# A change to a kernel

A Trainium2 kernel in raw Bass. Each change is traced through the code before it is run; then its result is given, and at the end why.

## The inputs

From the reference program:

~~~python
D_MODEL = 1024
BATCH = 1
SEQ = 512
DEPTH = 2
GRID_W = 64
N_HEADS = 16
N_KV_HEADS = 4
HEAD_DIM = D_MODEL // N_HEADS
GROUP = N_HEADS // N_KV_HEADS
Q_BLOCK = 128
ROPE_THETA = 10000.0
ATTN_QKV = N_HEADS * HEAD_DIM + 2 * N_KV_HEADS * HEAD_DIM
GLA_HEADS = 4
GLA_DK = D_MODEL // 2 // GLA_HEADS
GLA_DV = D_MODEL // GLA_HEADS
GLA_QK = GLA_HEADS * GLA_DK
GLA_V = GLA_HEADS * GLA_DV
GATE_RANK = 16
GATE_TAU = 16.0
GLA_CHUNK = 64
GLA_IN = 2 * GLA_QK + 2 * GLA_V + 2 * GATE_RANK
D_FF = 4 * D_MODEL
N_MIXERS = 2
N_ATTN = (DEPTH + 1) // 2
N_GLA = DEPTH // 2
EPS = 1e-6
DEPTH_2 = 1
CHUNK = 64
HEAD_DIM_2 = 64
A_HEADS = 4
A_LEFT_CHUNKS = 8
A_MAX_REL = 128
B_HEADS = 4
C_HEADS = 4
IDX_HEADS = 4
IDX_DIM = 64
TOPK_MAX = 256
N_BRANCH = 3
MIX_W = 256
D_FF_2 = 2816
CONV_W = 3
NEG = -1e30
N_IN = sum(COL_SIZES)
_drawn_inputs = setup_inputs
def setup_inputs(seed=0):
    out = dict(first_inputs(seed))
    for name, value in second_inputs(seed + 1).items():
        if name != "x":
            out[name + "_2"] = value
    return out
def setup_inputs(seed=0):
    import zlib
    import numpy as np
    out = dict(_drawn_inputs(seed))
    spreads = {}
    factors = {'attn_q_norm': 5.477,
     'attn_k_norm': 5.869,
     'b_ada_2': 2.711,
     'b_gate_2': 27.701,
     'rel_table_2': 4.588,
     'conv_b_2': 8.0,
     'gla_b_gate': 2.755}
    for name, (base, spread) in spreads.items():
        noise = np.random.default_rng([zlib.crc32(name.encode()), seed]).standard_normal(out[name].shape)
        drawn = base * np.exp(spread * noise) if base else spread * noise
        out[name] = __import__('jax').numpy.asarray(drawn.astype(out[name].dtype))
    for name, factor in factors.items():
        out[name] = (out[name] * factor).astype(out[name].dtype)
    return out
~~~

## The kernel

This version passes the check below. Parts that the changes do not touch are left out, as marked.

~~~python
from contextlib import ExitStack
import numpy as np
import concourse.bass as bass
import concourse.mybir as mybir
F32 = mybir.dt.float32
F32R = mybir.dt.float32r
ALU = mybir.AluOpType
ACT = mybir.ActivationFunctionType
AX = mybir.AxisListType.X
P = 128
S = 512
D = 1024
KT = D // P
TT = S // P
EPS = 1e-6
NEG = -1e30
TAKEN = -3e38
HD = 64
D_FF = 4096
MLP_UNITS = D_FF // 256
GLA_H = 4
GLA_DK = 128
GLA_DV = 256
CH = 64
NCH = S // CH
TOPK = 128
D_FF2 = 2816
FFN_UNITS = D_FF2 // 256
TAPS = 3
N_QKV, N_PROJ, N_MLP, N_GLA, N_MIX, N_GATE = 6, 4, 2 * MLP_UNITS, 13, 10, 16
N_FFN = 3 * FFN_UNITS
B_QKV = 0
B_WO0 = B_QKV + N_QKV
B_MLP0 = B_WO0 + N_PROJ
B_GLA = B_MLP0 + N_MLP
B_WO1 = B_GLA + N_GLA
B_MLP1 = B_WO1 + N_PROJ
B_MIX = B_MLP1 + N_MLP
B_GATE = B_MIX + N_MIX
B_WOUT = B_GATE + N_GATE
B_FFN = B_WOUT + N_PROJ
N_BLOCKS = B_FFN + N_FFN
N_ADA = 6 * D // 256
HALF_ADA = N_ADA // 2
PRM = {}
# ... lines 46 to 51 left out
N_PRM = _at
IDENT, HALVES, ROT_A, ROT_B, CAUSAL, ADMIT = (P * i for i in range(6))
RESET = 6 * P
N_CON = RESET + S
def build(nc, xT_d, wb_d, ada_d, prm_d, con_d, rope_d, gup_d, rel_d, sel_d, out_d, upto=99):
    with ExitStack() as ctx:
        def sb(name, shape, dt=F32, scope=ctx):
            return scope.enter_context(nc.sbuf_tensor(name, shape, dt))
        def sem(name):
            return ctx.enter_context(nc.semaphore(name))
# ... lines 62 to 76 left out
        ps = ctx.enter_context(nc.psum_tensor("ps", [P, 8, S], F32))
        trow = sq[:].rearrange("p a (b s) -> p (a b) s", s=S)
        def pc(name, i=0, n=1):
            return prm[:, PRM[name] + i:PRM[name] + i + n]
        def mat(at):
            return con[:, at:at + P]
        def scoped(specs):
            with ExitStack() as scope:
                return {n: sb(n, s, d, scope) for n, s, d in specs}
# ... lines 86 to 142 left out
        y = ff["y"]
        x_in = [sem(f"x_in{c}") for c in range(4)]
        prm_in, con_in, rope_in, rope2_in, gup_in = map(sem, ("prm_in", "con_in", "rope_in", "rope2_in", "gup_in"))
        ones_set, ident_set = sem("ones_set"), sem("ident_set")
        w_in = [sem("w_in0"), sem("w_in1")]
        hi_done, split_done = sem("hi_done"), sem("split_done")
        block_done = sem("block_done")
        n_sq, n_ssq, n_std = sem("n_sq"), sem("n_ssq"), sem("n_std")
        n_row, n_hi, n_app = sem("n_row"), sem("n_hi"), sem("n_app")
        chain = sem("dve_chain")
        achain = sem("act_chain")
        out_st = sem("out_st")
        links = {"d": 0, "a": 0}
        def link(dve, ins):
            links["d"] += 1
            ins.then_inc(chain, 1)
            dve.wait_ge(chain, links["d"])
        def alink(act, ins):
            links["a"] += 1
            ins.then_inc(achain, 1)
            act.wait_ge(achain, links["a"])
        def split_hi(act, b, slot):
            act.wait_ge(w_in[slot], _land(b, slot))
            if not (isinstance(b, int) and b < 2):
                act.wait_ge(block_done, b - 1)
            act.activation(w_hi[:, slot], w_raw[:, slot], ACT.Copy).then_inc(hi_done, 1)
        def _land(b, slot):
            return 16 * (b // 2 + 1) if isinstance(b, int) else (b - slot) * 8 + 16
        def split_lo(dve, b, slot):
            dve.wait_ge(hi_done, b + 1)
            dve.tensor_tensor(w_lo[:, slot], w_raw[:, slot], w_hi[:, slot].bitcast(F32), ALU.subtract).then_inc(split_done, 1)
        def quarter_hi(act, b, slot, i):
            if i == 0:
                act.wait_ge(w_in[slot], _land(b, slot))
                act.wait_ge(block_done, b - 1)
            w = slice(512 * i, 512 * i + 512)
            ins = act.activation(w_hi[:, slot, w], w_raw[:, slot, w], ACT.Copy)
            if i == 3:
                ins.then_inc(hi_done, 1)
        def quarter_lo(dve, b, slot, i):
            if i == 0:
                dve.wait_ge(hi_done, b + 1)
            w = slice(512 * i, 512 * i + 512)
            ins = dve.tensor_tensor(w_lo[:, slot, w], w_raw[:, slot, w], w_hi[:, slot, w].bitcast(F32), ALU.subtract)
            if i == 3:
                ins.then_inc(split_done, 1)
        def next_hi(act, b, slot):
            if not (isinstance(b, int) and b >= N_BLOCKS):
                split_hi(act, b, slot)
        def next_lo(dve, b, slot):
            if not (isinstance(b, int) and b >= N_BLOCKS):
                split_lo(dve, b, slot)
        def three(pe, out, w, h, start, stop):
            pe.matmul(out, w[0], h[0], start=start, stop=False)
            pe.matmul(out, w[0], h[1], start=False, stop=False)
            return pe.matmul(out, w[1], h[0], start=False, stop=stop)
        def wtile(slot, at):
            return w_hi[:, slot, at:at + P], w_lo[:, slot, at:at + P]
        def pe_block(pe, b, slot, hh, pair, rows=None, ntiles=2, each=None, tiles=range(KT)):
            pe.wait_ge(split_done, b + 1)
            for k in tiles:
                if rows is not None:
                    pe.wait_ge(n_app, rows + k + 1)
                if each is not None:
                    each(k)
                for n in range(ntiles):
                    last = three(pe, ps[:, 2 * pair + n, :], wtile(slot, k * 256 + n * P),
                                 (hh[0][:, k, :], hh[1][:, k, :]), k == 0, k == KT - 1)
            return last.then_inc(block_done, 1) if KT - 1 in tiles else last
        def pe_token_block(pe, b, slot, pair, width=256, count=True, after=None):
            pe.wait_ge(split_done, b + 1)
            for t in range(TT):
                out = ps[:, 2 * pair + t // 2, (t % 2) * 256:(t % 2) * 256 + width]
                for k in range(KT):
# ... lines 217 to 220 left out
                    last = pe.matmul(out, h_hi[:, k, rows], w_lo[:, slot, w], start=False, stop=k == KT - 1)
                if after is not None and t < TT - 1:
                    after(t)
            return last.then_inc(block_done, 1) if count else last
        def pair_(i):
            return ps[:, 2 * i:2 * i + 2, :]
        HH = (h_hi, h_lo)
        def squares(n):
            return ff["f_c"] if n == 7 else sq
        def act_square(act, n, j, src):
            if j >= 2:
                act.wait_ge(n_ssq, 4 * n + j - 1)
            elif n in (5, 7):
                act.wait_ge(n_app, 8 * (n - 1))
            elif n > 0:
                act.wait_ge(n_app, 8 * n)
            act.activation(squares(n)[:, j % 2].rearrange("p (a s) -> p a s", a=2), src[:, 2 * j:2 * j + 2, :], ACT.Square).then_inc(n_sq, 1)
        def pe_ssq(pe, n, j, bank):
            pe.wait_ge(n_sq, 4 * n + j + 1)
            for i in range(2):
                last = pe.matmul(ps[:, bank, :], ones[:], squares(n)[:, j % 2, i * S:(i + 1) * S],
                                 start=(j == 0 and i == 0), stop=(j == 3 and i == 1))
            last.then_inc(n_ssq, 1)
        def act_std(act, n, bank):
            act.wait_ge(n_ssq, 4 * n + 4)
            alink(act, act.activation(rstd[:], ps[:, bank, :], ACT.Ln, bias=pc("eps"), scale=1.0 / D))
            act.activation(rstd[:], rstd[:], ACT.Exp, scale=-0.5).then_inc(n_std, 1)
        def dve_rstd(dve, n):
            dve.wait_ge(n_std, n + 1)
        def act_norm_h(act, n, m, bank, shift=None):
            act_std(act, n, bank)
            for k in range(KT):
                act.wait_ge(n_row, 8 * m + k + 1)
                if shift is None:
                    act.activation(h_hi[:, k, :], trow[:, k % 4], ACT.Copy).then_inc(n_hi, 1)
                else:
                    act.activation(h_hi[:, k, :], trow[:, k % 4], ACT.Identity, bias=shift[:, k:k + 1]).then_inc(n_hi, 1)
        def dve_norm_h(dve, n, m, gain, shift=None):
            dve_rstd(dve, n)
            for k in range(KT + 2):
                if k < KT:
                    if k >= 4:
                        dve.wait_ge(n_app, 8 * n + k - 3)
                    dve.scalar_tensor_tensor(out=trow[:, k % 4], in0=x[:, k, :], scalar=gain[:, k:k + 1], in1=rstd[:],
                                             op0=ALU.mult, op1=ALU.mult).then_inc(n_row, 1)
                if k >= 2:
                    i = k - 2
                    dve.wait_ge(n_hi, 8 * m + i + 1)
                    dve.wait_ge(n_row, 8 * m + i + 1)
                    hi = h_hi[:, i, :].bitcast(F32)
                    if shift is None:
                        dve.tensor_tensor(h_lo[:, i, :], trow[:, i % 4], hi, ALU.subtract).then_inc(n_app, 1)
                    else:
                        dve.scalar_tensor_tensor(out=h_lo[:, i, :], in0=trow[:, i % 4], scalar=shift[:, i:i + 1], in1=hi,
                                                 op0=ALU.add, op1=ALU.subtract).then_inc(n_app, 1)
        def dve_norm_x(dve, n, gain):
            dve_rstd(dve, n)
            for k in range(KT):
                dve.scalar_tensor_tensor(out=x[:, k, :], in0=x[:, k, :], scalar=gain[:, k:k + 1], in1=rstd[:],
                                         op0=ALU.mult, op1=ALU.mult).then_inc(n_app, 1)
        def dve_norm_add(dve, n, gain):
            dve_rstd(dve, n)
            for k in range(KT + 1):
                if k < KT:
                    if k >= 4:
                        dve.wait_ge(n_app, 8 * n + k - 3)
                    dve.scalar_tensor_tensor(out=trow[:, k % 4], in0=y[:, k, :], scalar=gain[:, k:k + 1], in1=rstd[:],
                                             op0=ALU.mult, op1=ALU.mult).then_inc(y_row, 1)
                if k >= 1:
                    i = k - 1
                    dve.wait_ge(y_row, 8 * ynorms[n] + i + 1)
                    dve.tensor_tensor(x[:, i, :], x[:, i, :], trow[:, i % 4], ALU.add).then_inc(n_app, 1)
        y_row = sem("y_row")
        ynorms = {6: 0, 8: 1}
        proj_ev = sem("proj_ev")
        def proj_pair(i, j):
            return 3 if i < 2 and j == 0 else j % 2
        def pe_proj(pe, i, b0, hh, n, bank, each, tiles=range(KT)):
            for j in range(4):
                b = b0 + j
                if j >= 2:
                    pe.wait_ge(proj_ev, 4 * i + j - 1)
                pe_block(pe, b, b % 2, hh, proj_pair(i, j), each=each if j == 0 else None, tiles=tiles if j == 0 else range(KT))
                if j >= 1:
                    pe_ssq(pe, n, j - 1, bank)
            pe_ssq(pe, n, 3, bank)
        def act_proj(act, i, b0, n, src, bank):
            for j in range(4):
                b = b0 + j
                if j < 3:
                    next_hi(act, b + 2, b % 2)
                act.wait_ge(proj_ev, 4 * i + j + 1)
                act_square(act, n, j, src)
                if j == 3:
                    next_hi(act, b + 2, b % 2)
        def dve_proj(dve, i, b0, dst, add):
            for j in range(4):
                b = b0 + j
                dve.wait_ge(block_done, b + 1)
                d = dst[:, 2 * j:2 * j + 2, :]
                if add:
                    dve.tensor_tensor(d, d, pair_(proj_pair(i, j)), ALU.add).then_inc(proj_ev, 1)
                else:
                    dve.tensor_copy(d, pair_(proj_pair(i, j))).then_inc(proj_ev, 1)
                next_lo(dve, b + 2, b % 2)
        class Attention:
            def __init__(self, name, heads, causal, wide, nmax, total, rinv, ph, pl, th, tl):
                self.heads, self.causal, self.wide = heads, causal, wide
                self.nmax, self.total, self.rinv, self.ph, self.pl, self.th, self.tl = nmax, total, rinv, ph, pl, th, tl
                self.n = TT * heads
                self.S, self.top, self.exp, self.ri, self.hi, self.lo, self.T, self.th_c, self.tl_c, self.PV, self.oh, self.ol = (
                    sem(name + k) for k in ("_scores", "_max", "_exp", "_rinv", "_p_hi", "_p_lo", "_turned", "_t_hi", "_t_lo", "_pv", "_o_hi", "_o_lo"))
            def part(self, ap, u):
                n = self.tiles(u) * P
                return ap[:, u % 2 * 3 * P:u % 2 * 3 * P + n] if self.causal else ap[:, u % 2, 0:n]
            def tiles(self, u):
                return u % TT + 1 if self.causal else TT
        def pair_block(half, k):
            base, last = (0, 1) if half == 0 else (3 * P, 3)
            return base + 2 * P * k, P if k == last else 2 * P
        def turned_places(A, th, u):
            qt, n = u % TT, A.tiles(u)
            if A.wide:
                return [(th[:, (u // TT) % 2, :, qt * P:(qt + 1) * P], 0, n)]
            if qt < 2:
                return [(th[:, (0, P)[qt]:(P, 3 * P)[qt]].rearrange("p (c q) -> p c q", q=P), 0, n)]
            body = th[:, 3 * P:9 * P].rearrange("p (c q) -> p c q", q=2 * P)[:, :, (qt - 2) * P:(qt - 1) * P]
            return [(body, 0, 3)] + ([(th[:, 9 * P:10 * P].rearrange("p (c q) -> p c q", q=P), 3, 1)] if qt == 3 else [])
        def wait_turned(engine, A, u):
            head, qt = divmod(u, TT)
            if A.wide and qt == 0 and head >= 2:
                engine.wait_ge(A.PV, TT * (head - 1))
            if A.causal and head >= 1:
                engine.wait_ge(A.PV, 2 * head + qt // 2 - 1)
        def pe_attend(pe, A, u0, u1, operands, values_of, first, second=None, third=None, fill=None):
            def scores(u):
                head, qt = divmod(u, TT)
                if u == u0:
                    first()
                if u >= 2:
                    pe.wait_ge(A.exp if not A.causal else A.top, u - 1)
                r = slice(64 * (head % 2), 64 * (head % 2) + 64)
                qh, ql, kh, kl = operands(head)
                q, nk = slice(qt * P, (qt + 1) * P), A.tiles(u) * P
                three(pe, ps[:, 6 + u % 2, 0:nk], (qh[r, q], ql[r, q]), (kh[r, 0:nk], kl[r, 0:nk]), True, True).then_inc(A.S, 1)
            def turn(u):
                pe.wait_ge(A.lo, u + 1)
                if u >= 2:
                    pe.wait_ge(A.th_c, u - 1)
                    pe.wait_ge(A.tl_c, u - 1)
                for src, bank in ((A.ph, 2), (A.pl, 4)):
                    for c in range(A.tiles(u)):
                        w = slice(c * P, (c + 1) * P)
                        last = pe.transpose(ps[:, bank + u % 2, w].bitcast(F32R), A.part(src, u)[:, w], identr[:])
                last.then_inc(A.T, 1)
            def values(u):
                head, c = divmod(u, TT)
                if u == u0 + (0 if A.wide else 1) and third is not None:
                    third()
                if c < 2 and head >= 2:
                    pe.wait_ge(A.ol, head - 1)
                if A.wide:
                    if c == 0:
                        pe.wait_ge(A.th_c, TT * head + TT)
                        pe.wait_ge(A.tl_c, TT * head + TT)
                    last = three(pe, ps[:, head % 2, :], values_of(head, c), (A.th[:, head % 2, c, :], A.tl[:, head % 2, c, :]),
                                 c == 0, c == TT - 1)
                else:
                    pe.wait_ge(A.th_c, u + 1)
                    pe.wait_ge(A.tl_c, u + 1)
                    for k in range(c + 1):
                        at, n = pair_block(c // 2, k)
                        last = three(pe, ps[:, head % 2, (c + 1) * P - n:(c + 1) * P], values_of(head, k),
                                     (A.th[:, at:at + n], A.tl[:, at:at + n]), k == 0, k == c)
                last.then_inc(A.PV, 1)
            lag = 8 if A.wide else 5
            if second is not None:
                second(lambda t: scores(u0 + t))
            for s in range(u0 if second is None else u0 + 3, u1 + lag):
                if s < u1:
                    scores(s)
                if u0 <= s - 3 < u1:
                    turn(s - 3)
                if s == u1 + 2 and fill is not None:
                    fill()
                if u0 <= s - lag < u1 and (A.wide or (s - lag) % 2):
                    values(s - lag)
        def act_attend(act, A, u0, u1, source, dst, beside=None):
            def probs(u):
                act.wait_ge(A.top, u + 1)
                if u >= 3 and not A.causal:
                    act.wait_ge(A.lo, u - 2)
                n = A.tiles(u) * P
                act.activation(p_s[:, u % 3, 0:n], source(u), ACT.Exp, bias=A.nmax[:, u:u + 1],
                               accum_out=A.total[:, u:u + 1]).then_inc(A.exp, 1)
            def hi(u):
                act.wait_ge(A.ri, u + 1)
                if u >= 2:
                    act.wait_ge(A.T, u - 1)
                n = A.tiles(u) * P
                act.activation(A.part(A.ph, u), p_s[:, u % 3, 0:n], ACT.Copy, scale=A.rinv[:, u:u + 1]).then_inc(A.hi, 1)
            def turned(u):
                act.wait_ge(A.T, u + 1)
                wait_turned(act, A, u)
                src = ps[:, 2 + u % 2, :].rearrange("p (c q) -> p c q", q=P)
                for dst_, c, n in turned_places(A, A.th, u):
                    ins = act.activation(dst_, src[:, c:c + n, :], ACT.Copy)
                ins.then_inc(A.th_c, 1)
                if A.causal:
                    src = ps[:, 4 + u % 2, :].rearrange("p (c q) -> p c q", q=P)
                    for dst_, c, n in turned_places(A, A.tl, u):
                        ins = act.activation(dst_, src[:, c:c + n, :], ACT.Copy)
                    ins.then_inc(A.tl_c, 1)
            def out(head):
                r = slice(64 * (head % 2), 64 * (head % 2) + 64)
                act.wait_ge(A.PV, (TT if A.wide else 2) * (head + 1))
                act.activation(dst(head)[0][r], ps[r, head % 2, :], ACT.Copy).then_inc(A.oh, 1)
            lag = 9 if A.wide else 6
            for s in range(u0, u1 + lag):
                if u0 <= s - 4 < u1:
                    turned(s - 4)
                if u0 <= s - 1 < u1:
                    hi(s - 1)
                if s < u1:
                    probs(s)
                if u0 <= s - lag < u1 and (s - lag) % TT == TT - 1:
                    out((s - lag) // TT)
                if beside is not None:
                    beside(s)
        def dve_attend(dve, A, u0, u1, top, dst, beside=None):
            def rinv(u):
                dve.wait_ge(A.exp, u + 1)
                dve.reciprocal(A.rinv[:, u:u + 1], A.total[:, u:u + 1]).then_inc(A.ri, 1)
            def lo(u):
                dve.wait_ge(A.hi, u + 1)
                dve.wait_ge(A.ri, u + 1)
                if u >= 2:
                    dve.wait_ge(A.T, u - 1)
                n = A.tiles(u) * P
                dve.scalar_tensor_tensor(out=A.part(A.pl, u), in0=p_s[:, u % 3, 0:n], scalar=A.rinv[:, u:u + 1],
                                         in1=A.part(A.ph, u).bitcast(F32), op0=ALU.mult, op1=ALU.subtract).then_inc(A.lo, 1)
            def turned(u):
                if A.causal:
                    return
                dve.wait_ge(A.T, u + 1)
                wait_turned(dve, A, u)
                src = ps[:, 4 + u % 2, :].rearrange("p (c q) -> p c q", q=P)
                for dst_, c, n in turned_places(A, A.tl, u):
                    ins = dve.tensor_copy(dst_, src[:, c:c + n, :])
                ins.then_inc(A.tl_c, 1)
            def out(head):
                r = slice(64 * (head % 2), 64 * (head % 2) + 64)
                dve.wait_ge(A.oh, head + 1)
                hi, low = dst(head)
                dve.tensor_tensor(low[r], ps[r, head % 2, :], hi[r].bitcast(F32), ALU.subtract).then_inc(A.ol, 1)
            lag = 10 if A.wide else 7
            for s in range(u0, u1 + lag):
                if u0 <= s - 2 < u1:
                    lo(s - 2)
                if u0 <= s - 1 < u1:
                    rinv(s - 1)
                if s < u1:
                    top(s)
                if u0 <= s - 4 < u1:
                    turned(s - 4)
                if u0 <= s - lag < u1 and (s - lag) % TT == TT - 1:
                    out((s - lag) // TT)
                if beside is not None:
                    beside(s)
        A1 = Attention("a", 16, False, True, at_["a_nmax"], at_["a_sum"], at_["a_rinv"], at_["a_ph"], at_["a_pl"], at_["a_th"], at_["a_tl"])
        a_v_hi, a_v_lo, a_raw, a_aux, a_rs, a_rows, a_qhi, a_ready = map(sem, (
            "a_v_hi", "a_v_lo", "a_raw", "a_aux", "a_rs_s", "a_rows", "a_qhi", "a_ready"))
        V_BLOCK = N_QKV - 1
        two = lambda ap: ap.rearrange("p (a s) -> p a s", a=2)
        def attn_pe(pe):
            def aux(j):
                a = j
                if a == 0:
                    pe.wait_ge(con_in, 16)
                pe.wait_ge(a_raw, a + 1)
                if a >= 1:
                    pe.wait_ge(a_rows, a)
                for i in range(2):
                    pe.matmul(ps[:, 4 + i, :], mat(HALVES), at_["a_sq"][:, a % 2, i * S:(i + 1) * S], start=True, stop=True)
                for i in range(2):
                    last = pe.matmul(ps[:, 6 + i, :], mat(ROT_A), at_["a_g"][:, a % 2, i * S:(i + 1) * S], start=True, stop=True)
                last.then_inc(a_aux, 1)
            for j in range(N_QKV):
                b = B_QKV + j
                if j >= 2:
                    pe.wait_ge(a_raw, j - 1)
                if j == V_BLOCK:
                    pe_token_block(pe, b, b % 2, j % 2)
                else:
                    pe_block(pe, b, b % 2, HH, j % 2, rows=0 if j == 0 else None)
                if j >= 1:
                    aux(j - 1)
            pe.wait_ge(ident_set, 1)
            pe.wait_ge(a_v_lo, 1)
            pe.wait_ge(a_rows, V_BLOCK)
            def operands(h):
                if h == 4:
                    pe.wait_ge(a_ready, V_BLOCK)
                return at_["a_qh"][:, h // 2], at_["a_ql"][:, h // 2], at_["a_kh"][:, h // 8], at_["a_kl"][:, h // 8]
            def project():
                pe_block(pe, B_WO0, B_WO0 % 2, HH, proj_pair(0, 0), each=lambda k: pe.wait_ge(A1.ol, 2 * k + 2), tiles=range(KT - 1))
            pe_attend(pe, A1, 0, A1.n, operands,
                      lambda h, c: (at_["a_vh"][:, c, P * (h // 8):P * (h // 8) + P], at_["a_vl"][:, c, P * (h // 8):P * (h // 8) + P]),
                      first=lambda: pe.wait_ge(a_ready, 2), fill=project)
        def attn_act(act):
            def root(j):
                a = j
                act.wait_ge(a_aux, a + 1)
                if a >= 1:
                    act.wait_ge(a_rows, a)
                alink(act, act.activation(two(at_["a_rs"][:]), ps[:, 4:6, :], ACT.Ln, bias=pc("eps"), scale=1.0 / HD))
                act.activation(at_["a_rs"][:], at_["a_rs"][:], ACT.Exp, scale=-0.5).then_inc(a_rs, 1)
            def q_hi(j):
                a = j
                act.wait_ge(a_rows, a + 1)
                dst = at_["a_kh"][:] if a == 0 else at_["a_qh"][:, 2 * a - 2:2 * a]
                act.activation(dst, two(at_["a_rot"][:]), ACT.Copy).then_inc(a_qhi, 1)
# ... lines 543 to 562 left out
        def attn_dve(dve):
# ... lines 564 to 595 left out
            def top(u):
                dve.wait_ge(A1.S, u + 1)
                dve.tensor_reduce(A1.nmax[:, u:u + 1], ps[:, 6 + u % 2, :], AX, ALU.max, negate=True).then_inc(A1.top, 1)
            dve_attend(dve, A1, 0, A1.n, top, lambda h: (h_hi[:, h // 2], h_lo[:, h // 2]),
                       lambda s: quarter_lo(dve, B_WO0 + 1, (B_WO0 + 1) % 2, s - 10) if 10 <= s < 14 else None)
        m_relu, m_sq, m_hi, m_lo, m_out, m_add = map(sem, ("m_relu", "m_sq", "m_hi_s", "m_lo_s", "m_out", "m_add"))
        def mlp_in(pe, i, u, par, b, slot, rows=None):
            c = MLP_UNITS * i + u
            if not (isinstance(u, int) and u < 2):
                pe.wait_ge(m_relu, c - 1)
            pe_block(pe, b, slot, HH, par, rows=rows)
        def mlp_out(pe, i, u, par, b, slot, after=None):
# ... lines 608 to 610 left out
            for q in range(4):
                if not (isinstance(u, int) and u == 0 and q < 2):
                    pe.wait_ge(m_add, 4 * c + q - 1)
                for k in range(2):
# ... lines 615 to 622 left out
            def turn(it):
                for d in (1, 2):
                    mlp_in(pe, i, it * 2 + d, d % 2, it * 4 + (b0 + 2 * d - 1), (b0 + 1) % 2)
                    mlp_out(pe, i, it * 2 + (d - 1), (d - 1) % 2, it * 4 + (b0 + 2 * d), b0 % 2)
# ... lines 627 to 632 left out
            def after(q):
                if q >= 2:
                    pe_ssq(pe, n, q - 2, 2 * 1)
# ... lines 636 to 638 left out
        def mlp_act_in(act, i, u, par, b, slot, more=True):
            c = MLP_UNITS * i + u
            act.wait_ge(block_done, b + 1)
            if not (isinstance(u, int) and i == 0 and u < 2):
                act.wait_ge(m_lo, c - 1)
            act.activation(ml["m_r"][:, par].rearrange("p (a s) -> p a s", a=2), pair_(par), ACT.Relu).then_inc(m_relu, 1)
            split_hi(act, b + 2, slot)
            act.wait_ge(m_sq, c + 1)
            act.activation(ml["m_hi"][:, par], ml["m_r"][:, par].rearrange("p (a s) -> p a s", a=2), ACT.Copy).then_inc(m_hi, 1)
            if more:
                split_hi(act, b + 3, 1 - slot)
        def mlp_act(act, i, b0, n):
            mlp_act_in(act, i, 0, 0, b0, b0 % 2, more=False)
            def turn(it):
                for d in (1, 2):
                    mlp_act_in(act, i, it * 2 + d, d % 2, it * 4 + (b0 + 2 * d - 1), (b0 + 1) % 2)
# ... lines 655 to 663 left out
        def mlp_dve_add(dve, i, u, q, b):
            c = MLP_UNITS * i + u
            if q < 3:
                dve.wait_ge(m_out, 3 * c + q + 1)
            else:
                dve.wait_ge(block_done, b + 1)
            if not (isinstance(u, int) and u == 0 and i == 0):
                dve.wait_ge(m_add, 4 * c + q - 3)
            xd = x[:, 2 * q:2 * q + 2, :]
            dve.tensor_tensor(xd, xd, pair_(2 + q % 2), ALU.add).then_inc(m_add, 1)
# ... lines 674 to 690 left out
        def mlp_dve(dve, i, b0):
            mlp_dve_in(dve, i, 0, 0, b0, b0 % 2, prev=False)
            def turn(it):
                for d in (1, 2):
                    mlp_dve_in(dve, i, it * 2 + d, d % 2, it * 4 + (b0 + 2 * d - 1), (b0 + 1) % 2)
# ... lines 696 to 702 left out
            next_lo(dve, b0 + 2 * u + 3, (b0 + 1) % 2)
        g_ev, g_ev2, g_log, g_xr, g_x2, g_b, g_e1, g_e2, g_qk = map(sem, (
            "g_ev", "g_ev2", "g_logits", "g_x_ready", "g_soft", "g_cum", "g_exp", "g_expn", "g_qk"))
        g_aT, g_ac, g_az, g_am, g_kd, g_kT, g_kc, g_ckv, g_st, g_O, g_sq, g_ss, g_rt, g_oh, g_ol, g_row = map(sem, (
            "g_aT", "g_a_copied", "g_a_zero", "g_a_masked", "g_kd_s", "g_kT", "g_kt_s", "g_ckv", "g_states", "g_O", "g_sq",
            "g_ss", "g_root", "g_o_hi", "g_o_lo", "g_row"))
        g_or = sem("g_o_rooted")
        INV_TAU = 1.0 / 16.0
        chunks = lambda ap: ap.rearrange("p h (n c) -> p (h n) c", c=CH)
        def qk(t, d):
            return gl[t][:, 1 - d]
        def chunks_of(d):
            return list(range(NCH - 1)) if d == 0 else list(range(NCH - 1, 0, -1))
        def half_of(h, d=0):
            return 4 * ((h + d + 1) % 2)
        def chunk_bank(h, d, n):
            return ps[:, half_of(h, d) + 2 * (n % 2) + n // 4, ((n // 2) % 2) * 256:((n // 2) % 2) * 256 + 256]
        def gla_pe(pe, b0, rows):
            def logits(d):
                if d == 0:
                    pe.wait_ge(gup_in, 16)
                    pe.wait_ge(g_ev, 1)
                else:
                    pe.wait_ge(g_xr, GLA_H)
                for h in range(GLA_H):
                    last = pe.matmul(ps[:, 4 + h, :], gl["g_up"][:, d, h * P:(h + 1) * P], gl["g_z"][:], start=True, stop=True)
                last.then_inc(g_log, 1)
# ... lines 730 to 761 left out
            for h in range(GLA_H):
# ... lines 763 to 777 left out
                for i in range(2):
                    vcol = slice(h * 256 + i * P, h * 256 + (i + 1) * P)
                    for t in range(TT):
                        for d in range(2):
                            pe.matmul(ps[:, bank + i, t * P:(t + 1) * P], gl["g_v"][:, t, vcol], gl["g_a"][:, d, t, :],
                                      start=t == 0 and d == 0, stop=False)
                pe.wait_ge(g_st, 2 * h + 2)
                for i in range(2):
# ... lines 786 to 798 left out
            def gates(d):
                for h in range(GLA_H):
                    if h == 0:
                        act.wait_ge(g_log, d + 1)
                        if d == 1:
                            act.wait_ge(g_qk, 1)
                    act.activation(gl["g_x"][:, h, :], ps[:, 4 + h, :], ACT.Identity, bias=pc("gla_b", 4 * d + h)).then_inc(g_xr, 1)
                act.wait_ge(g_xr, GLA_H * (d + 1))
                t = gl["g_t"][:]
                alink(act, act.activation(t, gl["g_x"][:], ACT.Abs))
                alink(act, act.activation(t, t, ACT.Exp, scale=-1.0))
                act.activation(t, t, ACT.Ln, bias=1.0).then_inc(g_x2, 1)
            def exps(d):
                act.wait_ge(g_b, d + 1)
                act.activation(gl["g_dec"][:, d], gl["g_tot"][:], ACT.Exp, scale=INV_TAU)
                act.activation(gl["g_x"][:], gl["g_t"][:], ACT.Exp, scale=INV_TAU).then_inc(g_e1, 1)
                act.wait_ge(g_e1, d + 1)
                act.activation(gl["g_t"][:], gl["g_t"][:], ACT.Exp, scale=-INV_TAU).then_inc(g_e2, 1)
            def turned(h):
                for d in range(2):
                    act.wait_ge(g_kT, 2 * h + d + 1)
                    if h >= 1:
                        act.wait_ge(g_ckv, 4 * h)
                    act.activation(gl["g_kt"][:, d], ps[:, half_of(h) + 2 * d + 1, :].rearrange("p (t k) -> p t k", t=TT), ACT.Copy).then_inc(g_kc, 1)
# ... lines 823 to 865 left out
        def gla_dve(dve, b0):
# ... lines 867 to 884 left out
            def scaled(d):
                dve.wait_ge(g_e2, d + 1)
                dve.tensor_tensor(qk("g_q", d), gl["g_q"][:, 0], gl["g_x"][:], ALU.mult)
                dve.tensor_tensor(qk("g_k", d), gl["g_k"][:, 0], gl["g_t"][:], ALU.mult).then_inc(g_qk, 1)
            def decayed(h):
                for d in range(2):
                    if h >= 1:
                        dve.wait_ge(g_kT, 2 * h)
                    dec = gl["g_dec"][:, d, h, :].unsqueeze(2).to_broadcast([P, NCH, CH])
                    dve.tensor_tensor(gl["g_kd"][:, d].rearrange("p (n c) -> p n c", c=CH),
                                      qk("g_k", d)[:, h, :].rearrange("p (n c) -> p n c", c=CH), dec, ALU.mult).then_inc(g_kd, 1)
            def within(h):
                for d in range(2):
                    dve.wait_ge(g_aT, 2 * h + d + 1)
                    if h >= 1:
                        dve.wait_ge(g_O, h)
                        dve.wait_ge(g_am, 2 * h)
                    for r in (slice(0, CH), slice(CH, P)):
                        ins = dve.tensor_copy(gl["g_a"][r, d, :, r], ps[r, half_of(h) + 2 * d, :].rearrange("p (t c) -> p t c", t=TT)[:, :, r])
                    ins.then_inc(g_ac, 1)
# ... lines 905 to 940 left out
            def root(h):
                dve.wait_ge(g_rt, h + 1)
                for i in range(2):
                    if h == 0 and i == 0:
                        dve.wait_ge(n_app, 24)
                    ins = dve.scalar_tensor_tensor(out=sq[:, 1, i * S:(i + 1) * S], in0=ps[:, half_of(h) + i, :], scalar=pc("out_g", i),
                                                   in1=rstd[:], op0=ALU.mult, op1=ALU.mult)
                ins.then_inc(g_or, 1)
            def gated(h):
                dve.wait_ge(g_or, h + 1)
                for i in range(2):
                    r = gl["g_r"][:, 2 * h + i, :]
                    dve.tensor_tensor(r, r, sq[:, 1, i * S:(i + 1) * S], ALU.mult).then_inc(g_row, 1)
                for i in range(2):
                    f = 2 * h + i
                    dve.wait_ge(g_oh, f + 1)
                    dve.wait_ge(g_row, f + 1)
                    dve.tensor_tensor(h_lo[:, f, :], gl["g_r"][:, f, :], h_hi[:, f, :].bitcast(F32), ALU.subtract).then_inc(g_ol, 1)
# ... lines 959 to 970 left out
        def gla_pool(pool):
            for h in range(GLA_H):
                for d in range(2):
                    pool.wait_ge(g_ac, 2 * h + d + 1)
                    sign = 1 if d == 0 else -1
                    v = gl["g_a"][:, d]
                    pool.affine_select(out=v, in_=v, compare_op=ALU.is_ge, fill=0.0, base=0, pattern=[[0, TT], [sign, P]],
                                       channel_multiplier=-sign).then_inc(g_am, 1)
        ada_in, ada_row, ada_used, ada_sum, mod_set = [sem("ada_in0"), sem("ada_in1")], sem("ada_row"), sem("ada_used"), sem("ada_sum"), sem("mod_set")
        c_set, ada_acc_s = sem("c_set"), sem("ada_acc_s")
        def ada_pool(pool, half):
            def fetch(j):
                pool.dma_start(ml["ada_w"][:, j % 2], ada_d[j]).then_inc(ada_in[j % 2], 16)
# ... lines 984 to 1005 left out
        def ada_pe(pe, half):
            pe.wait_ge(ada_acc_s, KT * HALF_ADA * (half + 1))
            for j in range(2 * HALF_ADA):
                last = pe.matmul(ps[:, 3, j:j + 1], ml["ada_acc"][:, j // 2, (j % 2) * P:(j % 2) * P + P], ones[:, 0:1], start=True, stop=True)
            last.then_inc(ada_sum, 1)
        def ada_dve(dve, half):
            dve.wait_ge(ada_sum, half + 1)
            n = 2 * HALF_ADA
            link(dve, dve.tensor_tensor(modT[:, n * half:n * half + n], ps[:, 3, 0:n], pc("b_ada", n * half, n), ALU.add))
            for i, (at, one) in enumerate(((8, 1.0), (16, 0.0))):
                last = dve.scalar_tensor_tensor(out=gain2[:, 2 * half + i, :], in0=modT[:, n * half + at:n * half + at + 8], scalar=one,
                                                in1=pc("norm_g", 8 * (2 * half + i), 8), op0=ALU.add, op1=ALU.mult)
            last.then_inc(mod_set, 1)
            dve.wait_ge(mod_set, half + 1)
        X = Attention("x", 12, True, False, mx["x_nmax"], mx["x_sum"], mx["x_rinv"], mx["x_ph"], mx["x_pl"], mx["x_th"], mx["x_tl"])
        x_raw, x_aux, x_rot, x_chi, x_ready, x_hi, x_ev = map(sem, ("x_raw", "x_aux", "x_rot_s", "x_c_hi", "x_c_ready", "x_hi_ev", "x_ev"))
        i_S, i_relu, i_acc, f_raw, f_soft, f_row, f_pe, f_neg, bias_in, sel_in = map(sem, (
            "i_scores", "i_relu", "i_acc", "f_raw", "f_soft", "f_row", "f_pe", "f_neg", "bias_in", "sel_in"))
        SCORES = [(qt, h) for qt in range(1, TT) for h in range(4)]
        X_PAIR = {7: 3, 9: 0, 8: 1}
        TURNS = [(3, 1)] * 8 + [(3, 2)] * 8 + [(1, 2)] * 8
        CUM = trow[0:4, 3]
        F_LOG = rstd[0:4, :]
        mask_of = lambda qt: mx["x_mask"][:, (0, 2 * P, 5 * P)[qt - 1]:][:, 0:(qt + 1) * P]
        def x_operands(head):
            t = (head % 4) // 2
            if head >= 8:
                return mx["c_qh"][:, t], mx["c_ql"][:, t], mx["c_kh"][:, 0], mx["c_kl"][:, 0]
            return mx["b_qh"][:, t], mx["b_ql"][:, t], mx["b_kh"][:, t], mx["b_kl"][:, t]
        def x_values(head, c):
            if head >= 8:
                return mx["c_vh"][:, c], mx["c_vl"][:, c]
            w = slice(P * ((head % 4) // 2), P * ((head % 4) // 2) + P)
            return mx["b_vh"][:, c, w], mx["b_vl"][:, c, w]
        def x_dst(head):
            t = (head % 4) // 2 + 2 * (head // 4)
            return mx["x_yhi"][:, t], mx["x_ylo"][:, t]
        def mix_pe(pe, b0):
            def rotate(a):
                pe.wait_ge(x_raw, a + 1)
                if a >= 1:
                    pe.wait_ge(x_rot, a)
                for i in range(2):
                    last = pe.matmul(ps[:, 4 + i, :], mat(ROT_B), mx["x_g"][:, i * S:(i + 1) * S], start=True, stop=True)
                last.then_inc(x_aux, 1)
# ... lines 1051 to 1069 left out
            def negatives():
                pe.wait_ge(x_ev, 5)
                pe.wait_ge(sel_in, 16)
                pe.wait_ge(f_row, 1)
                for h in range(4):
                    pe.matmul(ps[:, 4 + h, :], con[0:4, RESET + h * P:RESET + (h + 1) * P], CUM, start=True, stop=True).then_inc(f_pe, 1)
# ... lines 1076 to 1101 left out
            def tokens(i, n0, n1):
                return pair_(i).rearrange("p a (b n) -> p (a b) n", n=256)[:, :, n0:n1]
# ... lines 1104 to 1142 left out
            def beside(u0, j):
                def work(s):
                    if s == u0 + 4:
                        take(j)
                    if u0 + 5 <= s < u0 + 9:
                        quarter_hi(act, b0 + j + 2, (b0 + j) % 2, s - u0 - 5)
                return work
# ... lines 1150 to 1156 left out
        def mix_dve(dve, b0):
            def tokens(i, n0, n1):
                return pair_(i).rearrange("p a (b n) -> p (a b) n", n=256)[:, :, n0:n1]
# ... lines 1160 to 1262 left out
            ROUNDS = {3: (0, 6), 4: (6, 9), 7: (15, 19)}
            BESIDE = {0: (9, 10)}
            BESIDE.update({4 * TT + 1 + i: (10 + i, 11 + i) for i in range(5)})
            BESIDE_B = {4 * TT: (19, 20)}
            BESIDE_B.update({4 * TT + 8 + 2 * i: (20 + i, 21 + i) for i in range(4)})
            def beside(u0, j, turns):
                def work(s):
                    if s == u0 + 4:
                        take(j)
                    if u0 + 9 <= s < u0 + 13:
                        quarter_lo(dve, b0 + j + 2, (b0 + j) % 2, s - u0 - 9)
                    if s in turns:
                        top_k(*turns[s])
                return work
# ... lines 1277 to 1285 left out
            dve_attend(dve, X, 4 * TT, 12 * TT, top, x_dst, beside(4 * TT, 9, BESIDE_B))
        t_sig, t_use, t_sum, t_hi, t_lo = map(sem, ("t_gate", "t_used", "t_merged", "t_hi", "t_lo"))
        def gate_pair(p, br):
            return 3 if p == 0 and br == 0 else br
        def gate_block(pe, p, br):
            if p == 0 and br == 0:
                pe.wait_ge(X.top, X.n)
            elif p >= 1:
                pe.wait_ge(t_use, 3 * p - 2 + br)
            b = B_GATE + 4 * p + br
            pe_block(pe, b, b % 2, HH, gate_pair(p, br))
        def merge_pe(pe, b0):
            for p in range(4):
# ... lines 1299 to 1305 left out
                for br in range(3):
# ... lines 1307 to 1311 left out
                    last.then_inc(t_br if br < 2 else block_done, 1)
        t_br = sem("t_branch")
        def merge_act(act, b0):
            for p in range(4):
# ... lines 1316 to 1328 left out
        def merge_dve(dve, b0):
            for p in range(4):
# ... lines 1331 to 1333 left out
                for br in range(3):
# ... lines 1335 to 1338 left out
                    dve.wait_ge(t_sig, 3 * p + br + 1)
                    if br == 0 and p >= 2:
                        dve.wait_ge(t_lo, p - 1)
                        dve.wait_ge(t_hi, p - 1)
# ... lines 1343 to 1354 left out
                next_lo(dve, b0 + 4 * p + 5, (b0 + 1) % 2)
        f_pr, f_ce, f_t1, f_conv, f_ge, f_gm, f_hs, f_ls, f_out, f_add, y_zero = map(sem, (
            "f_params", "f_current", "f_tap1", "f_conv", "f_gelu", "f_gated", "f_h_hi", "f_h_lo", "f_out", "f_added", "y_zero"))
        def ffn_up(pe, u, b, slot, rows=None):
            for which, pair in ((0, 0), (1, 1)):
                if not (isinstance(u, int) and u == 0):
                    pe.wait_ge((f_conv, f_gm)[which], u)
                pe_block(pe, b + which, (slot + which) % 2, HH, pair, rows=rows if which == 0 else None)
        def ffn_down(pe, u, b, slot, after=None):
            pe.wait_ge(f_ls, u + 1)
            pe.wait_ge(split_done, b + 1)
            for q in range(4):
                if not (isinstance(u, int) and u == 0 and q < 2):
                    pe.wait_ge(f_add, u * 4 + (q - 1))
                for k in range(2):
# ... lines 1370 to 1376 left out
        def f_par(u):
            return u % 2 if isinstance(u, int) else par_now[0]
        LOOPED = FFN_UNITS - 3
        def ffn_pe(pe, b0, n):
            ffn_up(pe, 0, b0, b0 % 2, rows=56)
            def unit(u, b, d):
                ffn_up(pe, u, b, (b0 + 3 * d - 1) % 2)
                par_now[0] = (d - 1) % 2
                ffn_down(pe, u - 1, b + 2, (b0 + 3 * d + 1) % 2)
# ... lines 1386 to 1394 left out
        def ffn_act(act, b0, n):
            def unit(u, b, d, first=False, last=False):
# ... lines 1397 to 1399 left out
                act.wait_ge(f_pr, u + 1)
                if not (isinstance(u, int) and u < 2):
                    act.wait_ge(f_gm, u - 1)
                for i in range(2):
# ... lines 1404 to 1411 left out
                act.activation(ff["f_hi"][:, p_], two(ff["f_r"][:, p_]), ACT.Copy).then_inc(f_hs, 1)
                if not first and not last:
                    split_hi(act, b + 4, slot)
            unit(0, b0, 0, first=True)
# ... lines 1416 to 1424 left out
        def ffn_dve(dve, b0):
            def params(u, d):
                at = PRM["conv"]
                src = prm[:, at + 8 * u:at + 8 * u + 8] if isinstance(u, int) else prm[:, bass.ds(u * 8 + at, 8)]
                dve.tensor_scalar(ff["f_prm"][:, d % 2, :], src, 1.0, None, ALU.mult).then_inc(f_pr, 1)
            def add(u, q, b):
                if q < 3:
                    dve.wait_ge(f_out, u * 3 + (q + 1))
                else:
                    dve.wait_ge(block_done, b + 1)
                if not (isinstance(u, int) and u == 0):
                    dve.wait_ge(f_add, u * 4 + (q - 3))
                yd = y[:, 2 * q:2 * q + 2, :]
                dve.tensor_tensor(yd, yd, pair_(2 + q % 2), ALU.add).then_inc(f_add, 1)
            def unit(u, b, d, first=False, last=False):
# ... lines 1440 to 1454 left out
                dve.wait_ge(f_ge, u + 1)
                if not (isinstance(u, int) and u < 2):
                    dve.wait_ge(f_ls, u - 1)
                dve.tensor_tensor(two(ff["f_r"][:, p_]), two(ff["f_c"][:, p_]), pair_(1), ALU.mult).then_inc(f_gm, 1)
# ... lines 1459 to 1484 left out
        def renorm_squares(act, n, src):
            for j in range(4):
                act.wait_ge(n_app, 8 * (n - 1) + 2 * j + 2)
                act_square(act, n, j, src)
        def pe_sums(pe, n, bank):
            for j in range(4):
                pe_ssq(pe, n, j, bank)
# ... lines 1492 to 1509 left out
        def load(b, slot):
            sp.wait_ge(e["split_done"], b - 1)
            sp.dma_start(e["w_raw"][:, slot], e["wb_d"][b]).then_inc(e["w_in"][slot], 16)
        def loads(b0, b1):
            with sp.Fori(0, (b1 - b0) // 2) as it:
                load(it * 2 + b0, b0 % 2)
                load(it * 2 + (b0 + 1), (b0 + 1) % 2)
            if (b1 - b0) % 2:
                load(b1 - 1, (b1 - 1) % 2)
# ... lines 1519 to 1547 left out
    def _(pool):
        pool.memset(e["ones"][:], 1.0).then_inc(e["ones_set"], 1)
        if upto >= 3:
            pool.wait_ge(e["A1"].ol, 16)
            e["ada_pool"](pool, 0)
        if upto >= 4:
            e["gla_pool"](pool)
        if upto >= 5:
            pool.wait_ge(e["g_ol"], 8)
            e["ada_pool"](pool, 1)
# ... lines 1558 to 1654 left out
def pack_block(w):
    return w.reshape(KT, P, 256).transpose(1, 0, 2).reshape(P, 2048)
def pack_wide(w):
    return w.reshape(2, P, 1024).transpose(1, 0, 2).reshape(P, 2048)
def columns(v):
    return v.reshape(-1, P).T
def zeros(*shape):
    return np.zeros(shape, np.float32)
# ... lines 1663 to 1670 left out
    def mlp(w1, w2):
        a = cols(w1)
        b = [pack_wide(w2[256 * u:256 * u + 256]) for u in range(MLP_UNITS)]
        seq = [a[0]]
        for u in range(1, MLP_UNITS):
            seq += [a[u], b[u - 1]]
        return seq + [b[-1]]
# ... lines 1678 to 1702 left out
def small_parameters(i):
    halves = lambda v: np.concatenate([v, v])[:, None]
    pad = lambda v: np.concatenate([v, zeros(P - len(v))])[:, None]
    conv = np.concatenate([i["conv_w_2"][0], i["conv_b_2"]], 0)
    conv = conv.reshape(4, FFN_UNITS, 2, P).transpose(3, 1, 2, 0).reshape(P, -1)
    parts = [columns(i["norm_mix"].reshape(-1)), columns(i["norm_mlp"].reshape(-1)), columns(i["final_norm"]),
             halves(i["attn_q_norm"][0]), halves(i["attn_k_norm"][0]), columns(i["gla_b_gate"].reshape(-1)),
             columns(i["gla_out_norm"].reshape(-1)), columns(i["b_ada_2"].reshape(-1)), columns(i["norm_g_2"].reshape(-1)),
             columns(i["b_gate_2"].reshape(-1)), pad(i["b_forget_2"][0]), conv, columns(i["c_2"].reshape(-1)),
             np.full((P, 1), EPS, np.float32), np.tile(i["rel_table_2"][0, :, -1][None], (P, 1))]
    return np.ascontiguousarray(np.concatenate(parts, 1))
# ... lines 1714 to 1728 left out
def rope_tables():
    f = np.float32
    theta = f(10000.0)
    t, d = np.arange(S), np.arange(P) % 64
    inv = theta ** (-np.arange(0, 32, 2, dtype=f) / f(32))
    pos = np.where((d < 32)[:, None], (t // 64)[None], (t % 64)[None]).astype(f)
    ang = pos * inv[d % 16][:, None]
    inv2 = theta ** (-np.arange(0, 64, 2, dtype=f) / f(64))
    ang2 = t.astype(f)[None] * inv2[d % 32][:, None]
    return np.stack([np.cos(ang), np.sin(ang), np.cos(ang2), np.sin(ang2)]).astype(f)
def kernel(**inputs):
    return _run(inputs, 99)
def _run(inputs, upto):
# ... lines 1742 to 1760 left out
    args = [nc.dram_tensor("in_" + k, v.shape, mybir.dt.from_np(v.dtype), kind="ExternalInput").ap() for k, v in arrays.items()]
    out = nc.dram_tensor("out_T", (D, S), F32, kind="ExternalOutput").ap()
# ... lines 1763 to 1766 left out
~~~

## The check

Each version is built for the chip and then run in the instruction-level simulator with its race detector on. The run must end, and the outputs must be finite and agree with the reference within bounds. A version can fail by a data race, a semaphore race, a deadlock, NaN or inf, wrong values, a read of memory that it has not written, or a refusal by the build. The simulator fills memory that was never written with NaN and refuses most reads of bytes that still belong to an earlier tile. The race detector takes semaphore waits and drains, with what follows from them, as order. Queue order serves between TensorE's matmuls and transposes, except in the row-tile case below; on another engine it does not order a compute instruction's write after an earlier compute instruction's read, whatever the distance. It also counts as data races, when nothing orders them, two engines on one PSUM bank and 32-partition quadrant, reads included; two matmuls from different row tiles of one tiling mode into one bank and quadrant; and two Pool instructions in which different Q7 cores both read or both write the same 16 partitions, the cores being counted from each operand's start partition. A wait on an engine's compute instruction covers its earlier compute instructions. Most reads of SBUF or PSUM bytes last written under another tensor's name are refused, padding included.

## Change 1, to the kernel above

~~~diff
--- before.py
+++ after.py
@@ -330,6 +330,8 @@
                 self.n = TT * heads
                 self.S, self.top, self.exp, self.ri, self.hi, self.lo, self.T, self.th_c, self.tl_c, self.PV, self.oh, self.ol = (
                     sem(name + k) for k in ("_scores", "_max", "_exp", "_rinv", "_p_hi", "_p_lo", "_turned", "_t_hi", "_t_lo", "_pv", "_o_hi", "_o_lo"))
+            def act_takes_low(self, u):
+                return self.causal and u % TT != TT - 1
             def part(self, ap, u):
                 n = self.tiles(u) * P
                 return ap[:, u % 2 * 3 * P:u % 2 * 3 * P + n] if self.causal else ap[:, u % 2, 0:n]
@@ -426,7 +428,7 @@
                 for dst_, c, n in turned_places(A, A.th, u):
                     ins = act.activation(dst_, src[:, c:c + n, :], ACT.Copy)
                 ins.then_inc(A.th_c, 1)
-                if A.causal:
+                if A.act_takes_low(u):
                     src = ps[:, 4 + u % 2, :].rearrange("p (c q) -> p c q", q=P)
                     for dst_, c, n in turned_places(A, A.tl, u):
                         ins = act.activation(dst_, src[:, c:c + n, :], ACT.Copy)
@@ -460,7 +462,7 @@
                 dve.scalar_tensor_tensor(out=A.part(A.pl, u), in0=p_s[:, u % 3, 0:n], scalar=A.rinv[:, u:u + 1],
                                          in1=A.part(A.ph, u).bitcast(F32), op0=ALU.mult, op1=ALU.subtract).then_inc(A.lo, 1)
             def turned(u):
-                if A.causal:
+                if A.act_takes_low(u):
                     return
                 dve.wait_ge(A.T, u + 1)
                 wait_turned(dve, A, u)
~~~

### Trace

1. Hunks.
   - Hunk 1 adds `act_takes_low(u)`: True for a causal object when `u % TT != 3`. It touches no memory.
   - Hunk 2, in `act_attend.turned`: ScalarE skips the low copy and its `tl_c` increment for X at u = 3, 7, 11, …. Source is bank 4 + u%2, destination `x_tl`.
   - Hunk 3, in `dve_attend.turned`: VectorE no longer returns early for those units. It waits on T, copies from bank 5 (u is odd) to `x_tl`, and increments `tl_c`.

2. Hunk 1: for A1 (`causal` False) the predicate is always False. ScalarE never takes low and VectorE always does, as before. For X, with TT = 4, units 0, 1, 2 stay on ScalarE and 3 goes to VectorE. Each unit still has exactly one `tl_c` increment, 48 in all for 12 heads, so the total agrees with waits of the form `u + 1`.

3. Legality of the new copy. VectorE may read PSUM and write SBUF; `tensor_copy` is one-source. For qt = 3, `turned_places` gives two pieces: `[3P:9P]` at column group P:2P with c = 0..2, and `[9P:10P]` with c = 3. Shapes are [128,3,128] and [128,1,128]. Only the second instruction increments; a wait covers the earlier instruction too. `at_["a_tl"]` is already written by the same kind of VectorE instruction. The declaration of `x_tl` is left out, but the ScalarE copies write through the same view.

4. Could the new wait lock up? VectorE `turned(3)` runs at s = 7 and waits T >= 4. PE `turn(3)` needs `lo >= 4`, issued at VectorE s = 5, plus `th_c >= 2` and `tl_c >= 2`, from ScalarE units 0 and 1. For u = 7, VectorE at s = 11 needs PV >= 2 + 1 - 1 = 2, which `values(3)` gives on PE at s = 8 after `tl_c >= 4` and `th_c >= 4`. All supplies come earlier, so no cycle appears here.

5. Is `tl_c` still increased in unit order? Take u = 2 (ScalarE) against u = 3 (VectorE). PE `turn(3)` waits `tl_c >= u - 1 = 2`, covering units 0 and 1 only. VectorE then waits only T >= 4; `wait_turned` for head 0 adds nothing. ScalarE unit 2 waits T >= 3 and first makes its high copy. Nothing makes VectorE's increment wait for ScalarE's unit-2 increment. So two increments, on two engines, can each be the third.

6. Who waits on value 3? `turn(4)` has `pe.wait_ge(A.tl_c, u - 1)`, which is `tl_c >= 3`. It means that ScalarE has read bank 4 for unit 2. VectorE's unit-3 increment can satisfy it instead. Does `th_c >= 3` cover unit 2's low read? No: `th_c` is incremented on the high copy, issued before the low copy, and a wait covers only earlier instructions. With a late ScalarE low copy, `turn(4)` would transpose into bank 4 while it is being read.

7. The opposite order: u = 4 (ScalarE) against u = 3 (VectorE). `turn(4)` needs `lo >= 5`; `lo(4)` runs at VectorE s = 6, before `turned(3)` at s = 7. ScalarE reaches `turned(4)` at its s = 8, after `hi(6)` and `probs(7)`. Those need `rinv(6)` and `top(7)`, both placed before `turned(3)` within VectorE's s = 7. `wait_turned` for u = 4 asks PV >= 2*1 + 0 - 1 = 1, met by `values(1)`, not by `values(3)`. So ScalarE can increment for unit 4 while VectorE is still copying unit 3. Then `tl_c >= 4` in `values(3)` and in `turn(5)` can be met by the wrong increment: `values(3)` may read `x_tl` for qt = 3 unwritten, and `turn(5)` may overwrite bank 5.

8. Does another wait restore the order? In `values(3)` the waits are `th_c >= 4` and `tl_c >= 4`; the former is all ScalarE. In `turn(5)`, `lo >= 6` is `lo(5)`, first in VectorE's s = 7, ahead of `turned(3)`. No printed line orders the copies. The same pattern recurs at each head boundary. The bodies of `mix_act`, `mix_dve` and `mix_pe` around the calls are partly left out, but these waits stand inside the printed functions.

9. Bank conflict between the new read and ScalarE: unit 3 high is bank 3, unit 4 high is bank 2 and low is bank 4, while VectorE reads bank 5. Distinct banks, no collision of those reads.

10. Weighing: the shared counter `tl_c` has two unordered producers, and its waits at 3 and 4 can be met by either one. The mixed increments exist on every schedule and are met at `turn(4)`; the bank and `x_tl` hazards of steps 6 and 7 follow from them only on some timings. The forecast is a semaphore race on `x_t_lo`, with a data race as the next possibility.

Verdict before the run: it fails with a semaphore race (chance of passing: 4 in 100).

### Result

The version failed with a semaphore race.

~~~text
SemaphoreRace: PE (I-11643) waits for semaphore $195 x_t_lo >= 4, which can be met by DVE (I-5252) (incremented it to 4) and also by Activation (I-2597) (incremented it to 5): on hardware the wait may pass after either.
~~~

## Trying a fix

Step 7 found this: PE's wait for `x_t_lo >= 4` can pass on DVE's unit-3 increment to 4 or on Activation's unit-4 increment, shown as 5. Step 5's handover from unit 2 to 3 needs the same order. Each incoming producer must wait for count `u`.

~~~diff
--- before.py
+++ after.py
@@ -430,4 +430,6 @@
                 ins.then_inc(A.th_c, 1)
                 if A.act_takes_low(u):
+                    if u >= TT and u % TT == 0:
+                        act.wait_ge(A.tl_c, u)
                     src = ps[:, 4 + u % 2, :].rearrange("p (c q) -> p c q", q=P)
                     for dst_, c, n in turned_places(A, A.tl, u):
@@ -465,4 +467,6 @@
                 if A.act_takes_low(u):
                     return
+                if A.causal:
+                    dve.wait_ge(A.tl_c, u)
                 dve.wait_ge(A.T, u + 1)
                 wait_turned(dve, A, u)
~~~

Both handovers now follow unit order, so every PE count has one meaning, with no new semaphore. VectorE at s = 7 waits for ScalarE's s = 6; ScalarE at s = 8 waits for VectorE's s = 7, whose printed inputs come from ScalarE by s = 6 and PE by s = 7. No cycle appears there. The remaining risk is a deadlock through left-out `top`, `take` or `top_k` code, or a hidden data race on `x_tl`; both look unlikely. Chance of passing: 90 in 100.

The patched version passed the check.

The patched version passed but was not run on a chip. It cures the fault with more order than needed. "Step 5's handover from unit 2 to 3 needs the same order" is false: `rinv(6)` already brings it. ScalarE's new wait closes unit 3 to 4; VectorE's is not needed for unit 2 to 3, and no run tested either alone. Given up: overlap of ScalarE's low copy with VectorE's, in different banks. The move to VectorE stays.

## Why change 1 failed

The rule, from the message: a wait that can be met by one engine's increment and, without it, also by another engine's is a race. Before the change ScalarE made every `tl_c` increment for X, and VectorE every one for A1, so each count had one meaning.

A chip could be harmed (not run): the architecture page of the Trainium skill says that engines synchronize only through semaphores, so `turn(5)` could overwrite bank 5 while VectorE reads it, or `values(3)` could read stale `x_tl`.

The trace in hindsight. The forecast was right, and step 7 decided it.

Step 5 is false: "Nothing makes VectorE's increment wait for ScalarE's unit-2 increment." `rinv(6)` precedes VectorE's `turned(3)` and waits exp >= 7, from `probs(6)`, which ScalarE issues after `turned(2)` in its s = 6.

Step 6 falls with it: "VectorE's unit-3 increment can satisfy it instead" is false for wait 3, so that bank 4 hazard is absent.

Step 10 repeats it: of its "waits at 3 and 4" only those at 4 can be met by either engine, and "met at `turn(4)`" should be `turn(5)`.

Step 8's "each head boundary" is too wide. The printed call `dve_attend(dve, X, 4 * TT, 12 * TT, ...)` starts VectorE's second call at unit 16, so its `top(16)` comes after `turned(15)`. ScalarE's `turned(16)` follows `probs(16)`, which waits for that `top(16)`, so units 15 and 16 cannot swap. The body of X's `top` is left out; this takes it to raise `X.top` once for each unit, as `probs` counts it.

Step 7's bank 5 and `x_tl` hazards are gone in the patched version: ScalarE cannot make unit 4's increment before VectorE has made unit 3's.

To carry over. When a copy that increments a counting semaphore moves to another engine for some units only, check for each wait value whether some increment that it does not count is ordered after neither the wait nor the increments that it counts, following indirect waits such as `rinv` on `exp` before calling a pair unordered.
